# A change to a kernel

A Trainium2 kernel in Tile. Each change is traced through the code before it is run; then its result is given, and at the end why.

## The inputs

From the reference program:

~~~python
D_MODEL = 1024
BATCH = 1
SEQ = 128
DEPTH = 1
DEC_BATCH = 1
DEC_SEQ = 1024
PAST_LEN = 128
GRID_W = 64
HEAD_DIM = 64
ATTN_WIDTH = D_MODEL // 2
N_Q_HEADS = ATTN_WIDTH // HEAD_DIM
N_KV_HEADS = N_Q_HEADS // 4
KV_GROUP = N_Q_HEADS // N_KV_HEADS
AXIS_DIM = HEAD_DIM // 2
ROPE_THETA = 10000.0
ATTN_SCALE = HEAD_DIM ** -0.5
Q_BLOCK = 128
MLSTM_WIDTH = D_MODEL - ATTN_WIDTH
MLSTM_HEADS = 4
MLSTM_DK = MLSTM_WIDTH // MLSTM_HEADS
MLSTM_DV = MLSTM_DK
CHUNK = 128
D_FF = -(-8 * D_MODEL // (3 * 256)) * 256
EPS = 1e-6
F32 = jnp.float32
SPLIT_WIDTHS = [N_Q_HEADS * HEAD_DIM, N_KV_HEADS * HEAD_DIM, N_KV_HEADS * HEAD_DIM,
                MLSTM_WIDTH, MLSTM_WIDTH, MLSTM_WIDTH, MLSTM_WIDTH, 4 * MLSTM_HEADS]
N_IN = sum(SPLIT_WIDTHS)
SPLIT_POINTS = [int(v) for v in np.cumsum(SPLIT_WIDTHS)[:-1]]
kernel_name = 'hybrid_gqa_mlstm_diffusion_step'
_drawn_inputs = setup_inputs
def setup_inputs(seed: int = 0) -> dict:
    key = jax.random.key(seed)
    ks = jax.random.split(key, 24)
    nrm = lambda k, shape, s=1.0: jax.random.normal(k, shape, F32) * s
    base_gate = jnp.array([0.0, 1.0, 0.0, 1.0], F32)[:, None] * jnp.linspace(3.0, 6.0, MLSTM_HEADS, dtype=F32)[None, :]
    return {
        'x_prompt': nrm(ks[0], (BATCH, SEQ, D_MODEL)),
        'x_sample': nrm(ks[1], (DEC_BATCH, DEC_SEQ, D_MODEL)),
        'cache_k': nrm(ks[2], (DEC_BATCH, DEPTH, PAST_LEN, N_KV_HEADS, HEAD_DIM)),
        'cache_v': nrm(ks[3], (DEC_BATCH, DEPTH, PAST_LEN, N_KV_HEADS, HEAD_DIM)),
        'state_C': nrm(ks[4], (DEC_BATCH, DEPTH, 2, MLSTM_HEADS, MLSTM_DK, MLSTM_DV), 0.1),
        'state_n': nrm(ks[5], (DEC_BATCH, DEPTH, 2, MLSTM_HEADS, MLSTM_DK), 0.1),
        'state_m': nrm(ks[6], (DEC_BATCH, DEPTH, 2, MLSTM_HEADS), 0.5),
        'c': nrm(ks[7], (DEC_BATCH, D_MODEL)),
        'c_ctx': nrm(ks[8], (D_MODEL,)),
        'w_ada': nrm(ks[9], (DEPTH, D_MODEL, 6 * D_MODEL), 0.5 * D_MODEL ** -0.5),
        'b_ada': nrm(ks[10], (DEPTH, 6 * D_MODEL), 0.02),
        'norm1_w': 1.0 + nrm(ks[11], (DEPTH, D_MODEL), 0.05),
        'w_in': nrm(ks[12], (DEPTH, D_MODEL, N_IN), D_MODEL ** -0.5),
        'gate_bias': base_gate + nrm(ks[13], (DEPTH, 4, MLSTM_HEADS), 0.1),
        'q_norm_w': 1.0 + nrm(ks[14], (DEPTH, HEAD_DIM), 0.05),
        'k_norm_w': 1.0 + nrm(ks[15], (DEPTH, HEAD_DIM), 0.05),
        'mlstm_norm_w': 1.0 + nrm(ks[16], (DEPTH, MLSTM_WIDTH), 0.05),
        'w_out': nrm(ks[17], (DEPTH, D_MODEL, D_MODEL), D_MODEL ** -0.5),
        'norm2_w': 1.0 + nrm(ks[18], (DEPTH, D_MODEL), 0.05),
        'w_gu': nrm(ks[19], (DEPTH, D_MODEL, 2 * D_FF), D_MODEL ** -0.5),
        'w_down': nrm(ks[20], (DEPTH, D_FF, D_MODEL), D_FF ** -0.5),
        'final_norm_w': 1.0 + nrm(ks[21], (D_MODEL,), 0.05),
    }
def setup_inputs(seed=0):
    import zlib
    import numpy as np
    out = dict(_drawn_inputs(seed))
    spreads = {}
    factors = {'cache_k': 8.0,
     'cache_v': 8.0,
     'state_C': 8.0,
     'state_n': 8.0,
     'state_m': 8.0,
     'q_norm_w': 8.0,
     'mlstm_norm_w': 8.0,
     'norm2_w': 3.832}
    for name, (base, spread) in spreads.items():
        noise = np.random.default_rng([zlib.crc32(name.encode()), seed]).standard_normal(out[name].shape)
        drawn = base * np.exp(spread * noise) if base else spread * noise
        out[name] = __import__('jax').numpy.asarray(drawn.astype(out[name].dtype))
    for name, factor in factors.items():
        out[name] = (out[name] * factor).astype(out[name].dtype)
    return out
~~~

## The kernel

This version passes the check below. Parts that the changes do not touch are left out, as marked.

~~~python
import math
from contextlib import ExitStack
import concourse.bass as bass
import concourse.tile as tile
from concourse import mybir
from concourse._compat import with_exitstack
F32 = mybir.dt.float32
F32R = mybir.dt.float32r
F16 = mybir.dt.float16
BF16 = mybir.dt.bfloat16
I32 = mybir.dt.int32
AF = mybir.ActivationFunctionType
ALU = mybir.AluOpType
AX = mybir.AxisListType
PSUM = bass.MemoryType.PSUM
DRAM = bass.MemoryType.DRAM
P = 128
D = 1024
KD = D // P
NB = 9
NBL = 8
TOK = NB * P
NQ = 8
NKV = 2
HD = 64
NH = 4
N_IN = 2832
D_FF = 2816
NF = D_FF // P
EPS = 1e-6
CB = 3
NCH = NB // CB
CT = CB * P
GROUPS = [(0, 4), (4, 4), (8, 4), (12, 5), (17, 5)]
LAST = [(0, 5), (5, 5), (10, 4), (14, 4), (18, 4)]
PAIRS = [(0, 1), (2, 3), (4,), (5, 6), (7, 8)]
QFIRST = [(0, 1), (2,), (3,)]
QREST = [(4,), (5,), (6,), (7,), (8,)]
@with_exitstack
def hybrid_step(ctx: ExitStack, tc: tile.TileContext, I: dict, O: dict):
    nc = tc.nc
    mm = nc.tensor.matmul
# ... lines 43 to 47 left out
    def nm(s):
        uid[0] += 1
        return f"{s}_{uid[0]}"
    def weave(main, side, n_main, n_side):
        due = 0.0
        for _ in main:
            due += n_side / n_main
            while due >= 1.0:
                next(side, None)
                due -= 1.0
    def emit(gen):
        for _ in gen:
            pass
    def chain(*gens):
        for g in gens:
            for v in g:
                yield v
    def xrow(b):
        if b == 0:
            return I["x_prompt"][0]
        return I["x_sample"][0, (b - 1) * P : b * P, :]
    def yrow(b):
        if b == 0:
            return O["y_prompt"][0]
        return O["y_sample"][0, (b - 1) * P : b * P, :]
# ... lines 73 to 77 left out
    cp = ctx.enter_context(tc.tile_pool(name="cp", bufs=1, reuse_waits="tile"))
    wp = ctx.enter_context(tc.tile_pool(name="wp", bufs=1, reuse_waits="tile"))
    drp = ctx.enter_context(tc.tile_pool(name="drp", bufs=1, space=DRAM, reuse_waits="tile"))
    es_b = ExitStack()
    psum = {"mm": es_b.enter_context(tc.tile_pool(name="pB", bufs=4, space=PSUM, reuse_waits="tile"))}
    def bank():
        return psum["mm"].tile([P, 512], F32, name=nm("mm"), tag="mm")
    q_d = [drp.tile([P, 512], F32, name=f"q_d{b}") for b in range(NB)]
    hm_d = drp.tile([TOK, 512], F32, name="hm_d")
    g_d = drp.tile([2, 2, D], F32, name="g_d")
    x1_d = [drp.tile([P, D], F32, name=f"x1_d{i}") for i in range(CB)]
    ident = cp.tile([P, P], F32, name="ident")
    dma(ident, I["k_ident"])
    def transpose(out, in_, n=P):
        nc.tensor.transpose(out, in_, ident[:n, :n])
    def bc(ap, axis, shape):
        return ap.unsqueeze(axis).to_broadcast(shape)
    def rsqrt(tp, ss, n, inv, cap=24):
        v = tp.tile([P, cap], F32, name=nm("rv"), tag="rv", bufs=2)[:, :n]
        y = tp.tile([P, cap], F32, name=nm("ry"), tag="ry", bufs=2)[:, :n]
        t = tp.tile([P, cap], F32, name=nm("rt"), tag="rt", bufs=2)[:, :n]
        h = tp.tile([P, cap], I32, name=nm("rh"), tag="rh", bufs=2)[:, :n]
# ... lines 100 to 102 left out
        for _ in range(3):
# ... lines 104 to 107 left out
    def sub(out, full, hi, eng):
        (dve if eng == "dve" else pool).tensor_tensor(out=out, in0=full, in1=hi, op=ALU.subtract)
    lo_count = [0]
    def load_piece(srcs, shape, dve_every=3):
        a, b = shape
        n = a * b
        def view(t):
            return t[:, :n].rearrange("p (a b) -> p a b", b=b)
        raw = wp.tile([P, 1024], F32, name=nm("raw"), tag="raw", bufs=2)
        hi = wp.tile([P, 1024], F32R, name=nm("whi"), tag="whi", bufs=5)
        lo = wp.tile([P, 1024], F32R, name=nm("wlo"), tag="wlo", bufs=5)
# ... lines 119 to 121 left out
        lo_count[0] += 1
        sub(lo[:, :n], raw[:, :n], hi[:, :n].bitcast(F32), "dve" if lo_count[0] % dve_every == 0 else "pool")
        return view(hi), view(lo)
    full_view = lambda v: v
    scale1 = cp.tile([P, KD, 2], F32, name="scale1")
    shift1 = cp.tile([P, KD, 2], F32, name="shift1")
    scale2 = cp.tile([P, KD, 2], F32, name="scale2")
    shift2 = cp.tile([P, KD, 2], F32, name="shift2")
    sil = cp.tile([P, KD, 2], F32, name="sil")
    bcol = cp.tile([P, 48], F32, name="bcol")
    ncol = cp.tile([P, 16], F32, name="ncol")
    vsc = cp.tile([P, 4], F32, name="vsc")
    es_a = ExitStack()
    pA = es_a.enter_context(tc.tile_pool(name="pA", bufs=4, space=PSUM, reuse_waits="tile"))
    def bankA():
        return pA.tile([P, 512], F32, name=nm("wi"), tag="wi")
    es1 = ExitStack()
    gp = es1.enter_context(tc.tile_pool(name="gp", bufs=1, reuse_waits="tile"))
    QT = gp.tile([P, 4, P], F32, name="QT")
    NM3 = gp.tile([P, 2, P], BF16, name="NM3")
    decb = gp.tile([P, P], F32, name="decb")
    maskb = gp.tile([P, 2, P], BF16, name="maskb")
    identb = gp.tile([P, P], BF16, name="identb")
    selb = gp.tile([P, 36], BF16, name="selb")
    es0 = ExitStack()
    p0 = es0.enter_context(tc.tile_pool(name="p0", bufs=1, reuse_waits="tile"))
    es_w = ExitStack()
    awp = es_w.enter_context(tc.tile_pool(name="awp", bufs=1, side="right", reuse_waits="tile"))
    crow = p0.tile([16, P], F32, name="crow")
    nc.scalar.dma_start(crow[0:8, :], I["c_ctx"].rearrange("(k p) -> k p", p=P))
    nc.scalar.dma_start(crow[8:16, :], I["c"][0].rearrange("(k p) -> k p", p=P))
    brow = p0.tile([48, P], F32, name="brow")
    nc.scalar.dma_start(brow, I["b_ada"][0].rearrange("(k p) -> k p", p=P))
    nrow = p0.tile([16, P], F32, name="nrow")
# ... lines 156 to 158 left out
    for n in range(2):
        for k in range(KD):
            aw = awp.tile([P, D], F32, name=f"aw0_{n}_{k}")
# ... lines 162 to 164 left out
    for b in range(NB):
        x_t = p0.tile([P, D], F32, name=f"x{b}")
# ... lines 167 to 170 left out
    cT = p0.tile([P, 16], F32, name="cT")
# ... lines 172 to 177 left out
    thc = p0.tile([P, 16], F32, name="thc")
# ... lines 179 to 183 left out
    def cols_from_rows(out, n, j, r2):
        ps = bank()
        for k in range(4):
            transpose(ps[:, 2 * k : 2 * k + 2], r2[:, k * P : (k + 1) * P], 2)
        dve.tensor_tensor(out=out[:, 4 * j : 4 * j + 4, :], in0=ps[:, 0:8].rearrange("p (k c) -> p k c", c=2),
                          in1=bc(bcol[:, n * KD + 4 * j : n * KD + 4 * j + 4], 2, [P, 4, 2]), op=ALU.add)
    def finish_scale(out, w0):
        dve.tensor_scalar(out=out, in0=out, scalar1=1.0, scalar2=None, op0=ALU.add)
        dve.tensor_tensor(out=out, in0=out, in1=bc(ncol[:, w0 : w0 + KD], 2, [P, KD, 2]), op=ALU.mult)
    for n, out in ((0, shift1), (1, scale1)):
# ... lines 194 to 197 left out
        for j in range(2):
            r2 = p0.tile([2, 512], F32, name=nm("r20"), tag="r20", bufs=2)
# ... lines 200 to 203 left out
    hp = ctx.enter_context(tc.tile_pool(name="hp", bufs=1, side="right", reuse_waits="tile"))
    hTh = [hp.tile([P, KD, CT], F32R, name=f"hTh{c}", tag=f"b{2 * c}") for c in range(NCH)]
    hTl = [hp.tile([P, KD, CT], F32R, name=f"hTl{c}", tag=f"b{2 * c + 1}") for c in range(NCH)]
    es_h = ExitStack()
    kvp = es_h.enter_context(tc.tile_pool(name="kvp", bufs=1, side="right", reuse_waits="tile"))
    kall = kvp.tile([P, 10, NKV, HD], F32, name="kall")
    vall = kvp.tile([P, 10, NKV, HD], F32, name="vall")
    G = kvp.tile([P, 2, P], F32, name="G")
    gbias = kvp.tile([P, 16], F32, name="gbias")
    for c in range(NCH):
        ssx = p0.tile([P, CB], F32, name=f"ssx{c}")
        for i in range(CB):
            jk = p0.tile([P, D], BF16, name=nm("jk"), tag="jk", bufs=2)
            act(jk, xs[c * CB + i], AF.Square, accum_out=ssx[:, i : i + 1])
        rs = rsqrt(p0, ssx, CB, 1.0 / D)
        for i in range(CB):
            b = c * CB + i
            cnd = 0 if b == 0 else 1
            act(xs[b], xs[b], AF.Copy, scale=rs[:, i : i + 1])
            for half in range(2):
                ps = bank()
                for j in range(4):
                    k = half * 4 + j
                    transpose(ps[:, j * P : (j + 1) * P], xs[b][:, k * P : (k + 1) * P])
                full = p0.tile([P, 4, P], F32, name=nm("full"), tag="full", bufs=3)
                for j in range(4):
                    k = half * 4 + j
                    dve.tensor_scalar(
                        out=full[:, j, :], in0=ps[:, j * P : (j + 1) * P],
                        scalar1=scale1[:, k, cnd : cnd + 1], scalar2=shift1[:, k, cnd : cnd + 1],
                        op0=ALU.mult, op1=ALU.add)
                hi = hTh[c][:, half * 4 : half * 4 + 4, i * P : (i + 1) * P]
                if half == 0:
                    nc.scalar.copy(hi, full)
                else:
                    dve.tensor_copy(hi, full)
                sub(hTl[c][:, half * 4 : half * 4 + 4, i * P : (i + 1) * P], full, hi.bitcast(F32), "pool")
    es0.close()
    ones2 = cp.tile([P, 2, 2], F32R, name="ones2")
    onesf = cp.tile([P, 2, 2], F32, name="onesf")
# ... lines 244 to 247 left out
    def ada_rest(adp):
        def a2(dt=F32):
            return adp.tile([P, 512], dt, name=nm("a2"), tag="a2", bufs=5)
        for n in (2, 3, 4, 5):
            for j in range(2):
                accs = [adp.tile([P, 512], F32, name=nm("acc"), tag=f"acc{c}", bufs=1) for c in range(2)]
                lo = n * D + j * 512
                for k in range(KD):
                    aw = a2()
                    dma(aw, w_ada[k * P : (k + 1) * P, lo : lo + 512])
                    if k == 0:
                        act(accs[0], aw, AF.Copy, scale=sil[:, k, 0:1])
                        dve.tensor_scalar(out=accs[1], in0=aw, scalar1=sil[:, k, 1:2], scalar2=None, op0=ALU.mult)
                    else:
                        pr = a2()
                        act(pr, aw, AF.Copy, scale=sil[:, k, 0:1])
# ... lines 264 to 277 left out
                if n in (3, 4):
                    dve.tensor_copy(r2, ps[0:2, :])
                    cols_from_rows(shift2 if n == 3 else scale2, n, j, r2)
                else:
                    b2 = a2()[0:2, :]
                    dma(b2, I["b_ada"][0:1, lo : lo + 512].to_broadcast([2, 512]))
                    dve.tensor_tensor(out=r2, in0=ps[0:2, :], in1=b2, op=ALU.add)
                    if n == 5:
                        dve.tensor_scalar(out=r2, in0=r2, scalar1=0.5, scalar2=None, op0=ALU.mult)
                    dma(g_d[0 if n == 2 else 1, :, j * 512 : (j + 1) * 512], r2)
            if n == 4:
                finish_scale(scale2, KD)
            yield
    def linear_tok(pieces, c0, n, evac, groups=PAIRS, new=bankA):
        for grp in groups:
            banks = [new() for _ in grp]
            for k in range(KD):
# ... lines 295 to 317 left out
    def evac_kvg(b, ps):
        bi = 9 if b == 0 else b - 1
        nc.scalar.copy(kall[:, bi], ps[:, 0:128].rearrange("p (h d) -> p h d", d=HD))
        nc.scalar.copy(vall[:, bi], ps[:, 128:256].rearrange("p (h d) -> p h d", d=HD))
        dve.tensor_tensor(
            out=Gv[:, :, :, 4 * b : 4 * b + 4],
            in0=ps[:, 256:272].rearrange("p (d t h) -> p d t h", d=2, t=2),
            in1=gbias.rearrange("p (d t h) -> p d t h", d=2, t=2), op=ALU.add)
    emit(linear_tok(kvg, 0, 272, evac_kvg))
    def gate_work(mlp):
        def g1(name, dt=F32, rows=P):
            return mlp.tile([P, P + 1], dt, name=name, tag="cs", bufs=18)[0:rows, 0:P]
# ... lines 330 to 371 left out
        for _ in range(10):
# ... lines 373 to 376 left out
        be, ae = g1("be", rows=1), g1("ae", rows=1)
# ... lines 378 to 385 left out
        def blk(t, d, lo, hi):
            return t[:, d * 64 + 4 * lo : d * 64 + 4 * hi]
        def blkh(t, d, h):
            v = t[:, d * 64 : d * 64 + 36].rearrange("p (b h) -> p b h", h=4)[:, 1:9, h]
            return v if d == 0 else v[:, ::-1]
        dve.tensor_copy(blk(d0, 0, 2, 9), blk(be, 0, 1, 8))
        dve.tensor_copy(blk(d0, 1, 1, 8), blk(be, 1, 2, 9))
# ... lines 393 to 407 left out
        for _ in range(8):
# ... lines 409 to 419 left out
        NM = g1("NM")
# ... lines 421 to 434 left out
        for _ in range(6):
# ... lines 436 to 441 left out
    def square_pieces(src):
        return [load_piece([(full_view, src[2 * j * P : (2 * j + 2) * P, :].rearrange("(a p) n -> p a n", p=P))], (2, 512))
                for j in range(4)]
    def norm_rope(qp, cc, ss, x, nb, nh, w, rb):
        skip = nb - (rb[1] - rb[0])
        n = nb * nh
        sq = qp.tile([P, 1024], F32, name=nm("nr0"), tag="nr0", bufs=1)[:, 0 : n * HD].rearrange("p (h d) -> p h d", d=HD)
        xf = x.rearrange("p b h d -> p (b h) d")
        act(sq, xf, AF.Square)
        ssum = qp.tile([P, 20], F32, name=nm("nrs"), tag="nrs", bufs=2)[:, :n]
# ... lines 452 to 458 left out
        t2 = qp.tile([P, 1024], F32, name=nm("nr1"), tag="nr0", bufs=1)[:, 0 : n * HD].rearrange("p (b h d) -> p b h d", b=nb, d=HD)
        for i, b in enumerate(range(rb[0], rb[1])):
            s4 = ss[:, b, :].rearrange("p (a f) -> p a f", a=2)
            x4 = x[:, skip + i].rearrange("p h (a f) -> p h a f", a=2)
            t4 = t2[:, skip + i].rearrange("p h (a f) -> p h a f", a=2)
            for f in range(2):
                dve.tensor_tensor(
# ... lines 466 to 470 left out
        pool.tensor_tensor(out=x[:, skip:], in0=x[:, skip:], in1=bc(cc[:, rb[0] : rb[1], :], 2, [P, m, nh, HD]), op=ALU.mult)
        dve.tensor_tensor(out=x[:, skip:], in0=x[:, skip:], in1=t2[:, skip:], op=ALU.add)
    def k_work(qp, cc, ss, kw):
        norm_rope(qp, cc, ss, kall[:, 9:10], 1, NKV, kw, (0, 0))
# ... lines 475 to 480 left out
        qone = qp.tile([1, P], F32, name="qone")
        dve.memset(qone, 1.0)
        vm = qp.tile([P, 4], F32, name="vm")
        dve.tensor_reduce(out=vm[:, 0:1], in_=vall, axis=AX.XYZ, op=ALU.max, apply_absolute_value=True)
        for _ in range(3):
# ... lines 486 to 488 left out
        v1 = qp.tile([1, 4], F32, name="v1")
# ... lines 490 to 494 left out
        for _ in range(4):
# ... lines 496 to 500 left out
    def evac_q(qp, cc, ss, qw):
        held = {}
        def evac(b, ps):
            grp = next(g for g in QFIRST + QREST if b in g)
            if b == grp[0]:
                held["t"] = qp.tile([P, 2, NQ, HD], F32, name=nm("qraw"), tag="qraw", bufs=2)
            qr = held["t"]
            nc.scalar.copy(qr[:, b - grp[0]], ps.rearrange("p (h d) -> p h d", d=HD))
            if b == grp[-1]:
                nb = len(grp)
                norm_rope(qp, cc, ss, qr[:, 0:nb], nb, NQ, qw, (max(grp[0], 1) - 1, grp[-1]))
                for i, bb in enumerate(grp):
                    dma(q_d[bb], qr[:, i].rearrange("p h d -> p (h d)"))
        return evac
    mlp = es1.enter_context(tc.tile_pool(name="mlp", bufs=1, reuse_waits="tile"))
    mwh = mlp.tile([P, 512], F32, name="mwh")
    dma(mwh, I["mlstm_norm_w"][0:1, :].to_broadcast([P, 512]))
    dve.tensor_scalar(out=mwh, in0=mwh, scalar1=0.5, scalar2=None, op0=ALU.mult)
    def qcol(i, d, b, h):
        c = d * 64 + b * 4 + h
        return QT[:, i, c : c + 1]
    MB = 9
    def head_pieces(h):
        pieces = []
        for j in range(4):
            rows = w_in[2 * j * P : (2 * j + 2) * P, 768:2816].rearrange("(a p) (t g n) -> p a t g n", p=P, t=4, g=NH)
            pieces.append(load_piece(
                [((lambda v, a=a: v[:, a, :].rearrange("p (t n) -> p t n", t=4)), rows[:, a, :, h, :]) for a in range(2)],
                (2, 512)))
        return pieces
    def head_project(h, st):
# ... lines 532 to 534 left out
        def evac(b, ps):
            kt = mlp.tile([P, P], F32, name=nm("kt"), tag="kt", bufs=MB)
            act(kt, ps[:, 0:P], AF.Copy, scale=P ** -0.5)
            va = mlp.tile([P, P + 1], F32, name=nm("va"), tag="va", bufs=MB)
            dve.tensor_copy(va[:, 0:P], ps[:, P : 2 * P])
            pool.memset(va[:, P : P + 1], 1.0)
            th = mlp.tile([P, P], F32, name=nm("th"), tag="th", bufs=2)
            act(th, ps[:, 2 * P : 3 * P], AF.Tanh, scale=0.5)
            so = mlp.tile([P, P], F32, name=nm("so"), tag="so", bufs=MB)
# ... lines 544 to 546 left out
            kT = mlp.tile([P, P], F32, name=nm("kT"), tag="kT", bufs=MB)
            nc.scalar.copy(kT, pt[:, 0:P])
            st["b"][b] = (kT, kt, va, so)
        def q_group(cs):
# ... lines 551 to 558 left out
            for ps, c in zip(banks, cs):
                qT = mlp.tile([P, CT], F32, name=nm("qT"), tag="qTm", bufs=2 * NCH)
                dve.tensor_copy(qT, ps[:, 0:CT])
                st["q"][c] = qT
        yield from q_group((0, 1))
        yield from q_group((2,))
        yield from linear_tok(pieces, P, 3 * P, evac)
    def head_mlstm(h, st):
        blocks = st["b"]
        states = {}
        for d in range(2):
            order = list(range(1, NB)) if d == 0 else list(range(NBL, 0, -1))
            c0 = mlp.tile([P, P + 1], F32, name=nm("cs"), tag="cs", bufs=18)
            dma(c0[:, 0:P], I["state_C"][0, 0, d, h])
            dma(c0[:, P : P + 1], I["state_n"][0, 0, d, h].rearrange("(p o) -> p o", o=1))
            states[d, order[0]] = c0
            def weighted(b):
                wv = mlp.tile([P, P + 1], F32, name=nm("wv"), tag="wv", bufs=2)
                dve.tensor_scalar(out=wv, in0=blocks[b][2], scalar1=qcol(1, d, b, h), scalar2=None, op0=ALU.mult)
                return wv
# ... lines 579 to 581 left out
            for j, b in enumerate(seq):
# ... lines 583 to 587 left out
                cn = mlp.tile([P, P + 1], F32, name=nm("cs"), tag="cs", bufs=18)
                if b == 0:
                    dve.tensor_copy(cn, pc[:, 0 : P + 1])
                    dma(O["new_state_C"][0, 0, d, h], cn[:, 0:P])
                    dma(O["new_state_n"][0, 0, d, h].rearrange("(p o) -> p o", o=1), cn[:, P : P + 1])
                else:
                    col = d * 64 + b * 4 + h
                    dve.scalar_tensor_tensor(out=cn, in0=states[d, b], scalar=decb[:, col : col + 1], in1=pc[:, 0 : P + 1],
# ... lines 596 to 598 left out
        hm = mlp.tile([P, NB, P], F32, name=nm("hm"), tag="hm", bufs=1)
        ssh = mlp.tile([P, NB], F32, name=nm("ssh"), tag="ssh", bufs=1)
        def weights(b):
# ... lines 602 to 607 left out
            dt = mlp.tile([P, 2, P], F32, name=nm("dt"), tag="dt", bufs=2)
            for d in range(2):
                act(dt[:, d], pd[:, (d + 1) * P : (d + 2) * P], AF.Exp, bias=qcol(0, d, b, h))
            sd = mlp.tile([P, 2, P], F32, name=nm("sd"), tag="sd", bufs=2)
# ... lines 612 to 615 left out
        for b in range(NB):
            qTb, sd = ahead.pop(0)
            _, _, va, so = blocks[b]
            nu = mlp.tile([P, 2, P + 1], F32, name=nm("nu"), tag="nu", bufs=2)
# ... lines 620 to 622 left out
            if b > 0:
# ... lines 624 to 626 left out
                it = mlp.tile([P, 2, P + 1], F32, name=nm("it"), tag="it", bufs=1)
# ... lines 628 to 634 left out
            if b > 0:
                dve.tensor_tensor(out=nu, in0=pnv, in1=it, op=ALU.add)
            else:
                dve.tensor_copy(nu, pnv)
            dn = mlp.tile([P, 2], F32, name=nm("dn"), tag="dn", bufs=3)
# ... lines 640 to 647 left out
            jk = mlp.tile([P, P], BF16, name=nm("jkh"), tag="jkh", bufs=1)
# ... lines 649 to 655 left out
    def beside(*sides):
        due = [0.0] * len(sides)
        while True:
            for i, (g, rate) in enumerate(sides):
                due[i] += rate
                while due[i] >= 1.0:
                    next(g, None)
                    due[i] -= 1.0
            yield
    es_r = ExitStack()
    ada = ada_rest(es_r.enter_context(tc.tile_pool(name="adp", bufs=1, side="right", reuse_waits="tile")))
    sts = [{} for _ in range(NH)]
    gates = gate_work(mlp)
    weave(head_project(0, sts[0]), beside((gates, 0.55), (ada, 0.4)), 56, 56)
    emit(gates)
    scan = head_mlstm(0, sts[0])
    weave(head_project(1, sts[1]), beside((scan, 1.1), (ada, 0.4)), 56, 56)
    emit(scan)
    scan = head_mlstm(1, sts[1])
    weave(head_project(2, sts[2]), beside((scan, 1.1), (ada, 0.55)), 56, 56)
    emit(scan)
    emit(ada)
    es_r.close()
    es_r = ExitStack()
    qp = es_r.enter_context(tc.tile_pool(name="qp", bufs=1, side="right", reuse_waits="tile"))
    qw = qp.tile([P, HD], F32, name="qw")
    kw = qp.tile([P, HD], F32, name="kw")
# ... lines 683 to 685 left out
    def tables(w):
        cc = qp.tile([P, NBL, HD], F32, name=nm("cc"), tag="cc")
        ss = qp.tile([P, NBL, HD], F32, name=nm("ss"), tag="ss")
        dma(cc, I["k_cos"].rearrange("(b p) d -> p b d", p=P))
        dma(ss, I["k_sin"].rearrange("(b p) d -> p b d", p=P))
        pool.tensor_tensor(out=cc, in0=cc, in1=bc(w, 1, [P, NBL, HD]), op=ALU.mult)
        s5 = ss.rearrange("p b (a g f) -> p b a g f", a=2, g=2)
        w4 = w.rearrange("p (a g f) -> p a g f", a=2, g=2)
        for g in range(2):
            pool.tensor_tensor(out=s5[:, :, :, g], in0=s5[:, :, :, g], in1=bc(w4[:, :, 1 - g], 1, [P, NBL, 2, 16]), op=ALU.mult)
        return cc, ss
    cc, ss = tables(kw)
    kwork = k_work(qp, cc, ss, kw)
    scan = head_mlstm(2, sts[2])
    weave(head_project(3, sts[3]), beside((scan, 1.1), (kwork, 0.3)), 56, 56)
    emit(scan)
    emit(kwork)
    scan = head_mlstm(3, sts[3])
    cc, ss = tables(qw)
    w_q = square_pieces(w_in[:, 0:512])
    ev_q = evac_q(qp, cc, ss, qw)
    weave(linear_tok(w_q, 0, 512, ev_q, QFIRST), scan, 24, 66)
    emit(scan)
    es1.close()
    es_a.close()
    es_b.close()
    big = [hp.tile([P, KD * CT], F32R, name=f"kst{kv}", tag=f"b{kv}") for kv in range(NKV)]
# ... lines 713 to 731 left out
    ap = ctx.enter_context(tc.tile_pool(name="ap", bufs=1, reuse_waits="tile"))
    ap2 = ctx.enter_context(tc.tile_pool(name="ap2", bufs=1, reuse_waits="tile"))
    es_b = ExitStack()
    psum["mm"] = es_b.enter_context(tc.tile_pool(name="pB0", bufs=2, space=PSUM, reuse_waits="tile"))
    psum["S"] = es_b.enter_context(tc.tile_pool(name="pS0", bufs=2, space=PSUM, reuse_waits="tile"))
    psum["po"] = None
    vs = ap.tile([P, 10, NKV, 2, HD], F16, name="vs")
# ... lines 739 to 743 left out
    def attention(c, oT, done):
        late = []
        for i in range(CB):
            b = c * CB + i
            nk = 1 if b == 0 else NB
            qr = ap.tile([P, NQ, HD], F32, name=nm("qr"), tag="qr", bufs=1)
            nc.scalar.dma_start(qr.rearrange("p h d -> p (h d)"), q_d[b])
            qT = ap.tile([P, NQ, P], F32R, name=nm("qT"), tag="qT", bufs=1)
# ... lines 752 to 763 left out
            for h in range(NQ):
                kv = h // 4
                if h % 2 == 0:
                    phT = ap2.tile([P, 2, NB, P], F16, name=nm("phT"), tag="phT", bufs=2)
                    plT = ap2.tile([P, 2, NB, P], F16, name=nm("plT"), tag="plT", bufs=2)
                pr = ap2.tile([P, 3, CT], F32, name=nm("pr"), tag="pr", bufs=2)
                ph = ap2.tile([P, 3, CT], F16, name=nm("ph"), tag="ph", bufs=2)
                pl = ap2.tile([P, 3, CT], F16, name=nm("pl"), tag="pl", bufs=2)
                st = ap.tile([P, 4], F32, name=nm("st"), tag="st", bufs=4)
                if b == 0:
                    prv, phv, plv = pr[:, 0:1, 0:P], ph[:, 0:1, 0:P], pl[:, 0:1, 0:P]
                    parts, w, c0 = 1, P, NB * P
                else:
                    prv, phv, plv = pr, ph, pl
                    parts, w, c0 = 3, CT, 0
                S = psum["S"].tile([P, 3, 512], F32, name=nm("S"), tag="S")
                for n in range(parts):
                    for t in range(2):
                        mm(S[:, n, 0:w], qT[:, h, :], kst[kv][:, t, c0 + n * w : c0 + (n + 1) * w], start=(t == 0), stop=(t == 1))
                Sv = S[:, 0:parts, 0:w]
                dve.tensor_reduce(out=st[:, 0:1], in_=Sv, axis=AX.XY, op=ALU.max, negate=True)
                act(prv, Sv, AF.Exp, bias=st[:, 0:1], accum_out=st[:, 1:2])
                dve.reciprocal(st[:, 2:3], st[:, 1:2])
                dve.tensor_scalar(out=st[:, 3:4], in0=st[:, 2:3], scalar1=2.0 ** 14, scalar2=None, op0=ALU.mult)
                act(prv, prv, AF.Copy, scale=st[:, 3:4])
                dve.tensor_copy(phv, prv)
                sub(plv, prv, phv, "pool")
                dma_t = nc.sync.dma_start_transpose
                dma_t(phT[:, h % 2, 0:nk, :], phv.rearrange("p a b -> p (a b)"))
                dma_t(plT[:, h % 2, 0:nk, :], plv.rearrange("p a b -> p (a b)"))
                yield
                if late and h % 2 == 1:
                    late.pop()()
                    yield
                if h % 2 == 1:
                    def values(phT=phT, plT=plT, kv=kv, nk=nk, b=b, i=i, j=h // 2):
                        po = psum["po"].tile([P, 512], F32, name=nm("po"), tag="po") if psum["po"] else bank()
                        for n in range(nk):
                            vi = 9 if b == 0 else n
                            v = vs[:, vi, kv].rearrange("p t d -> p (t d)")
                            mm(po[:, 0:256], v, phT[:, :, n, :], start=(n == 0), stop=False)
                            mm(po[:, 0:256], v, plT[:, :, n, :], start=False, stop=(n == nk - 1))
                        ol = ap2.tile([64, 256], F32, name=nm("ol"), tag="ol", bufs=1)
                        act(ol, po[64:128, 0:256], AF.Copy, scale=vsc[64:128, 1:2])
                        for g in range(2):
                            dve.scalar_tensor_tensor(out=oT[64 * g : 64 * g + 64, j, i * P : (i + 1) * P],
                                                     in0=po[0:64, g * P : (g + 1) * P], scalar=vsc[0:64, 1:2],
                                                     in1=ol[:, g * P : (g + 1) * P], op0=ALU.mult, op1=ALU.add)
                        if j == 3:
                            done.add(i)
                    late.append(values)
        late.pop()()
        yield
    def new_oT():
        return ap2.tile([P, 4, CT], F32, name=nm("oT"), tag="oT", bufs=1)
    oT = new_oT()
    done = set()
    att = attention(0, oT, done)
    weave(linear_tok(w_q, 0, 512, ev_q, QREST, bank), chain(key_stacks(), att), 40, 11)
    es_r.close()
    es_h.close()
    ft = ctx.enter_context(tc.tile_pool(name="ft", bufs=1, side="right", reuse_waits="tile"))
    fp = ctx.enter_context(tc.tile_pool(name="fp", bufs=1, side="right", reuse_waits="tile"))
    def a_tiles():
        return (hp.tile([P, KD, CT], F32R, name=nm("aTh"), tag="b2"),
                hp.tile([P, KD, CT], F32R, name=nm("aTl"), tag="b3"))
    def new_x1(c):
        x1 = hp.tile([P, CB, D], F32, name=nm("x1"), tag=f"b{4 + c % 2}")
        for i in range(CB):
            dma(x1[:, i, :], xrow(c * CB + i) if c < 2 else x1_d[i])
        return [x1[:, i, :] for i in range(CB)]
    def gate_bc(idx, c, n):
        cs = slice(n * 512, (n + 1) * 512)
        gl = ft.tile([P, 512], F32, name=nm("gl"), tag="gl", bufs=1)
        dma(gl, g_d[idx, 1:2, cs].to_broadcast([P, 512]))
        if c > 0:
            return lambda b: gl
        gx = ft.tile([P, 512], F32, name=nm("gx"), tag="gx", bufs=1)
        dma(gx, g_d[idx, 0:1, cs].to_broadcast([P, 512]))
        return lambda b: gx if b == 0 else gl
    def t2():
        return ft.tile([P, 512], F32, name=nm("t2"), tag="t2", bufs=3)
    def add_gated(x1, ps, g, n):
        cs = slice(n * 512, (n + 1) * 512)
        t = t2()
        dve.tensor_tensor(out=t, in0=ps, in1=g, op=ALU.mult)
        dve.tensor_tensor(out=x1[:, cs], in0=x1[:, cs], in1=t, op=ALU.add)
    def three_blocks(lhs, pieces, nk, done):
        for grp in ((0,), (1, 2)):
            banks = [bank() for _ in grp]
            for k in range(nk):
                wh, wl = pieces[k // 2]
                for ps, i in zip(banks, grp):
                    ah, al = lhs(k, i)
                    mm(ps, ah, wh[:, k % 2, :], start=(k == 0), stop=False)
                    mm(ps, ah, wl[:, k % 2, :], start=False, stop=False)
                    mm(ps, al, wh[:, k % 2, :], start=False, stop=(k == nk - 1))
                if k % 2 == 1:
                    yield
            for ps, i in zip(banks, grp):
                done(i, ps)
    def out_pieces(half):
        ws = []
        for n in range(2):
            pieces = []
            for j in range(2):
                r0 = half * 512 + 2 * j * P
                rows = w_out[r0 : r0 + 2 * P, n * 512 : (n + 1) * 512].rearrange("(a p) n -> p a n", p=P)
                pieces.append(load_piece([(full_view, rows)], (2, 512)))
            ws.append(pieces)
        return ws
    def out_gates():
        gs = []
        for n in range(2):
            gl = ft.tile([P, 512], F32, name=nm("gl"), tag=("gl", "gx")[n], bufs=1)
            dma(gl, g_d[0, 1:2, n * 512 : (n + 1) * 512].to_broadcast([P, 512]))
            gs.append(gl)
        return gs
    def out_block(ws, n, th, tl):
        ps = bank()
        for k in range(4):
            wh, wl = ws[n][k // 2]
            mm(ps, th[:, k], wh[:, k % 2, :], start=(k == 0), stop=False)
            mm(ps, th[:, k], wl[:, k % 2, :], start=False, stop=False)
            mm(ps, tl[:, k], wh[:, k % 2, :], start=False, stop=(k == 3))
        return ps
    def prefill(x1s, gs, gx):
        ath, atl = a_tiles()
        ws = out_pieces(1)
        def load_hm(b):
            if b == NB:
                return None
            hm = t2()
            dma(hm, hm_d[b * P : (b + 1) * P, :])
            return hm
        ahead = load_hm(0)
        for b in range(NB):
            c, i = divmod(b, CB)
            s = b % 6
            th, tl = (t[:, s // 3 * 4 : s // 3 * 4 + 4, s % 3 * P : (s % 3 + 1) * P] for t in (ath, atl))
            hm, ahead = ahead, load_hm(b + 1)
            ps = bank()
            for j in range(4):
                transpose(ps[:, j * P : (j + 1) * P], hm[:, j * P : (j + 1) * P])
            psv = ps.rearrange("p (j x) -> p j x", j=4)
            nc.scalar.copy(th, psv)
            sub(tl, psv, th.bitcast(F32), "dve")
            yield
            for n in range(2):
                cs = slice(n * 512, (n + 1) * 512)
                ps = out_block(ws, n, th, tl)
                g = gx[n] if b == 0 else gs[n]
                if c < 2:
                    add_gated(x1s[c][i], ps, g, n)
                else:
                    xt = t2()
                    dma(xt, xrow(b)[:, cs])
                    t = t2()
                    dve.tensor_tensor(out=t, in0=ps, in1=g, op=ALU.mult)
                    dve.tensor_tensor(out=xt, in0=xt, in1=t, op=ALU.add)
                    dma(x1_d[i][:, cs], xt)
                yield
    def attn_out(c, a, oT, gs, gx=None, ready=None, then=None):
        ws = None
        x1 = a["x1"]
        a["rs"] = []
        for i in range(CB):
            while ready is not None and i not in ready:
                yield False
            b = c * CB + i
            if gx is None and i != 1:
                t = ap.tile([P, NQ, P], F32R, name=nm("mx"), tag="qT", bufs=1)
                th, tl = t[:, 0:4], t[:, 4:8]
            else:
                th, tl = mix_spare
            o = oT[:, :, i * P : (i + 1) * P]
            nc.scalar.copy(th, o)
            sub(tl, o, th.bitcast(F32), "dve")
            yield True
            ws = ws or out_pieces(0)
            for n in range(2):
                ps = out_block(ws, n, th, tl)
                add_gated(x1[i], ps, gx[n] if b == 0 else gs[n], n)
                yield True
            a["rs"].append(stats(x1, i))
            if then is not None and i > 0:
                yield from then(i - 1)
        if then is not None:
            yield from then(CB - 1)
    def stats(x1, i):
        s1 = fp.tile([P, 1], F32, name=nm("s1"), tag="s1", bufs=3)
        jk = ft.tile([P, D], BF16, name=nm("jk"), tag="t2", bufs=3)
        act(jk, x1[i], AF.Square, accum_out=s1)
        return rsqrt(fp, s1, 1, 1.0 / D, 1)
    def norm2(c, a, i):
        x1 = a["x1"][i]
        if "h2" not in a:
            a["h2"] = a_tiles()
        th, tl = a["h2"]
        r = a["rs"][i]
        cnd = 0 if c * CB + i == 0 else 1
        for half in range(2):
            y = t2()
            act(y, x1[:, half * 512 : (half + 1) * 512], AF.Copy, scale=r)
            ps = bank()
            for j in range(4):
                transpose(ps[:, j * P : (j + 1) * P], y[:, j * P : (j + 1) * P])
            full = fp.tile([P, 4, P], F32, name=nm("fl"), tag="fl", bufs=1)
            for j in range(4):
                k = half * 4 + j
                dve.tensor_scalar(
                    out=full[:, j, :], in0=ps[:, j * P : (j + 1) * P],
                    scalar1=scale2[:, k, cnd : cnd + 1], scalar2=shift2[:, k, cnd : cnd + 1],
                    op0=ALU.mult, op1=ALU.add)
            oh = th[:, half * 4 : half * 4 + 4, i * P : (i + 1) * P]
            nc.scalar.copy(oh, full)
            sub(tl[:, half * 4 : half * 4 + 4, i * P : (i + 1) * P], full, oh.bitcast(F32), "dve")
            yield True
    def gate_up(a, f0, nf):
        th, tl = a["h2"]
        acts = a["act"] = []
        for f in range(f0, f0 + nf):
            pg, pu = bank(), bank()
            for off, ps in ((0, pg), (D_FF, pu)):
                src = w_gu[:, off + f * P : off + (f + 1) * P].rearrange("(k p) n -> p k n", p=P)
                wh, wl = load_piece([(full_view, src)], (KD, P))
                for k in range(KD):
                    mm(ps[:, 0:CT], wh[:, k, :], th[:, k, :], start=(k == 0), stop=False)
                    mm(ps[:, 0:CT], wh[:, k, :], tl[:, k, :], start=False, stop=False)
                    mm(ps[:, 0:CT], wl[:, k, :], th[:, k, :], start=False, stop=(k == KD - 1))
                yield
            tn = fp.tile([P, CT], F32, name=nm("tn"), tag="tn", bufs=2)
            act(tn, pg[:, 0:CT], AF.Tanh, scale=0.5)
            dve.scalar_tensor_tensor(out=tn, in0=tn, scalar=1.0, in1=pu[:, 0:CT], op0=ALU.add, op1=ALU.mult)
            dve.tensor_tensor(out=tn, in0=tn, in1=pg[:, 0:CT], op=ALU.mult)
            hl = fp.tile([P, 2, CT], F32R, name=nm("hl"), tag="hl", bufs=5)
            ah, al = hl[:, 0], hl[:, 1]
            nc.scalar.copy(ah, tn)
            sub(al, tn, ah.bitcast(F32), "pool")
            acts.append((ah, al))
    def down(c, a, f0, nf, n):
        g = gate_bc(1, c, n)
        acts = a["act"]
        pieces = []
        for j in range(0, nf, 2):
            m = min(2, nf - j)
            rows = w_down[(f0 + j) * P : (f0 + j + m) * P, n * 512 : (n + 1) * 512].rearrange("(a p) n -> p a n", p=P)
            pieces.append(load_piece([(full_view, rows)], (m, 512)))
        yield from three_blocks(
            lambda k, i: (acts[k][0][:, i * P : (i + 1) * P], acts[k][1][:, i * P : (i + 1) * P]),
            pieces, nf, lambda i, ps: add_gated(a["x1"][i], ps, g(c * CB + i), n))
    def finish(c, a):
        x1 = a["x1"]
        fw = []
        for n in range(2):
            fw.append(ft.tile([P, 512], F32, name=nm("fw"), tag=("gl", "gx")[n], bufs=1))
            dma(fw[n], I["final_norm_w"][n * 512 : (n + 1) * 512].rearrange("(o n) -> o n", o=1).to_broadcast([P, 512]))
        for i in range(CB):
            r = stats(x1, i)
            for n in range(2):
                v = x1[i][:, n * 512 : (n + 1) * 512]
                dve.scalar_tensor_tensor(out=v, in0=v, scalar=r, in1=fw[n], op0=ALU.mult, op1=ALU.mult)
            dma(yrow(c * CB + i), x1[i])
            yield
    def down_last(c, a, f0, nf):
        gs, ws = [], []
        for n in range(2):
            pieces = []
            for j in range(0, nf, 2):
                rows = w_down[(f0 + j) * P : (f0 + j + 2) * P, n * 512 : (n + 1) * 512].rearrange("(a p) n -> p a n", p=P)
                pieces.append(load_piece([(full_view, rows)], (2, 512)))
            ws.append(pieces)
            gl = ft.tile([P, 512], F32, name=nm("gl"), tag=("gl", "gx")[n], bufs=1)
            dma(gl, g_d[1, 1:2, n * 512 : (n + 1) * 512].to_broadcast([P, 512]))
            gs.append(gl)
        for i in range(CB):
            sl = slice(i * P, (i + 1) * P)
            for n in range(2):
                ps = bank()
                for k in range(nf):
                    wh, wl = ws[n][k // 2]
                    ah, al = a["act"][k][0][:, sl], a["act"][k][1][:, sl]
                    mm(ps, ah, wh[:, k % 2, :], start=(k == 0), stop=False)
                    mm(ps, ah, wl[:, k % 2, :], start=False, stop=False)
                    mm(ps, al, wh[:, k % 2, :], start=False, stop=(k == nf - 1))
                cs = slice(n * 512, (n + 1) * 512)
                t = t2()
                dve.tensor_tensor(out=t, in0=ps, in1=gs[n], op=ALU.mult)
                dve.tensor_tensor(out=a["x1"][i][:, cs], in0=a["x1"][i][:, cs], in1=t, op=ALU.add)
            yield
    cur, nxt = {}, {}
    cur["x1"], nxt["x1"] = new_x1(0), new_x1(1)
    gs = out_gates()
    gx = []
    gx_all = wp.tile([P, D], F32, name="gx_all", tag="raw", bufs=2)
    dma(gx_all, g_d[0, 0:1, :].to_broadcast([P, D]))
    for n in range(2):
        gx.append(gx_all[:, n * 512 : (n + 1) * 512])
    oT0 = oT
    side = chain(prefill((cur["x1"], nxt["x1"]), gs, gx),
                 attn_out(0, cur, oT0, gs, gx, done, lambda i: norm2(0, cur, i)))
    for k, _ in enumerate(att):
        for _ in range(1):
            if next(side, None) is False:
                break
    es_b.close()
    for name, bufs in (("mm", 4), ("po", 1), ("S", 1)):
        psum[name] = ctx.enter_context(tc.tile_pool(name="p3" + name, bufs=bufs, space=PSUM, reuse_waits="tile"))
    while len(cur.get("rs", ())) < CB:
        next(side)
    oT = new_oT()
    att = attention(1, oT, set())
    for _ in side:
        next(att)
    for c in range(NCH):
        if c + 1 < NCH:
            weave(chain(*[chain(gate_up(cur, f0, nf), down(c, cur, f0, nf, 0), down(c, cur, f0, nf, 1)) for f0, nf in GROUPS[:-1]]),
                  att, 66, 44)
            emit(att)
            emit(attn_out(c + 1, nxt, oT, out_gates()))
            f0, nf = GROUPS[-1]
            emit(gate_up(cur, f0, nf))
            n2 = chain(*[norm2(c + 1, nxt, i) for i in range(CB)])
            weave(chain(down(c, cur, f0, nf, 0), down(c, cur, f0, nf, 1)), n2, 8, 6)
            emit(n2)
            emit(finish(c, cur))
            if c + 2 < NCH:
                oT = new_oT()
                att = attention(c + 2, oT, set())
                cur, nxt = nxt, {"x1": new_x1(c + 2)}
            else:
                cur = nxt
        else:
            for f0, nf in LAST[:-1]:
                emit(chain(gate_up(cur, f0, nf), down(c, cur, f0, nf, 0), down(c, cur, f0, nf, 1)))
            emit(gate_up(cur, *LAST[-1]))
            fin = finish(c, cur)
            for _ in down_last(c, cur, *LAST[-1]):
                next(fin, None)
TC_OPTS = dict(schedule_with_timeline_sim=True)
_INS = ["x_prompt", "x_sample", "cache_k", "cache_v", "state_C", "state_n", "state_m", "c", "c_ctx",
        "w_ada", "b_ada", "norm1_w", "w_in", "gate_bias", "q_norm_w", "k_norm_w", "mlstm_norm_w",
        "w_out", "norm2_w", "w_gu", "w_down", "final_norm_w"]
_OUTS = [("y_prompt", (1, 128, 1024)), ("y_sample", (1, 1024, 1024)), ("new_cache_k", (1, 1, 128, 2, 64)),
         ("new_cache_v", (1, 1, 128, 2, 64)), ("new_state_C", (1, 1, 2, 4, 128, 128)),
         ("new_state_n", (1, 1, 2, 4, 128)), ("new_state_m", (1, 1, 2, 4))]
def _constants():
    import numpy as np
    f = np.float32
    i = np.arange(P)
    neg = f(-1.0e30)
    mask = np.stack([np.where(i[:, None] <= i[None, :], f(0), neg), np.where(i[:, None] >= i[None, :], f(0), neg)])
    t = np.arange(NBL * P)
    grid = 64
    inv = np.power(f(10000.0), -np.arange(0, 32, 2, dtype=f) / f(32)).astype(f)
    cos, sin = [], []
    for ids in (t // grid, t % grid):
        ang = ids.astype(f)[:, None] * inv
        cos.append(np.concatenate([np.cos(ang), np.cos(ang)], 1))
        sin.append(np.concatenate([-np.sin(ang), np.sin(ang)], 1))
    sel = np.zeros((P, 36), f)
    sel[np.arange(108), np.arange(108) % 36] = 1.0
    return {"k_sel": sel, "k_ident": np.eye(P, dtype=f), "k_mask": mask.astype(f),
            "k_cos": np.concatenate(cos, 1).astype(f), "k_sin": np.concatenate(sin, 1).astype(f)}
def kernel(**inputs):
    import numpy as _np
    import concourse.bacc as _bacc
    from concourse.bass_utils import run_bass_kernel_spmd as _run
    nc = _bacc.Bacc("TRN2", target_bir_lowering=False, num_devices=1)
    arrays, ins, outs = {}, {}, {}
    host = {n: inputs[n] for n in _INS}
    host.update(_constants())
    for name, a in host.items():
        a = _np.ascontiguousarray(a)
        arrays[f"in_{name}_dram"] = a
        ins[name] = nc.dram_tensor(f"in_{name}_dram", a.shape, mybir.dt.from_np(a.dtype), kind="ExternalInput").ap()
    for name, shape in _OUTS:
        outs[name] = nc.dram_tensor(f"out_{name}_dram", shape, F32, kind="ExternalOutput").ap()
    with tile.TileContext(nc, **TC_OPTS) as tc:
        hybrid_step(tc, ins, outs)
    r = _run(nc, [arrays], core_ids=[0])
    return tuple(r.results[0][f"out_{name}_dram"] for name, _ in _OUTS)
~~~

## The check

Each version is built for the chip and then run in the instruction-level simulator with its race detector on. The run must end, and the outputs must be finite and agree with the reference within bounds. A version can fail by a data race, a semaphore race, a deadlock, NaN or inf, wrong values, a read of memory that it has not written, or a refusal by the build. The simulator fills memory that was never written with NaN and refuses most reads of bytes that still belong to an earlier tile. Tile gives a tile its slot at its first write; tiles of one tag take their slots in the order in which the code first writes them, while other ready work may be reordered; a deadlock over slots is found when the kernel is built.

## Change 1, to the kernel above

~~~diff
--- before.py
+++ after.py
@@ -963,7 +963,7 @@
         r = a["rs"][i]
         cnd = 0 if c * CB + i == 0 else 1
         for half in range(2):
-            y = t2()
+            y = t2() if half else fp.tile([P, 512], F32, name=nm("y"), tag="y", bufs=1)
             act(y, x1[:, half * 512 : (half + 1) * 512], AF.Copy, scale=r)
             ps = bank()
             for j in range(4):
@@ -1075,10 +1075,24 @@
     att = attention(1, oT, set())
     for _ in side:
         next(att)
+    def groups(c, a, lst):
+        for f0, nf in lst:
+            yield from gate_up(a, f0, nf)
+            yield from down(c, a, f0, nf, 0)
+            yield from down(c, a, f0, nf, 1)
+    def previous(c, a):
+        if c > 0:
+            yield from finish(c - 1, a["prev"])
+        if c == 1:
+            a["next"]["x1"] = new_x1(2)
+            yield
+    cur["next"] = nxt
     for c in range(NCH):
         if c + 1 < NCH:
-            weave(chain(*[chain(gate_up(cur, f0, nf), down(c, cur, f0, nf, 0), down(c, cur, f0, nf, 1)) for f0, nf in GROUPS[:-1]]),
-                  att, 66, 44)
+            main = groups(c, cur, GROUPS[:-1])
+            for _ in range(4):
+                next(main)
+            weave(main, chain(previous(c, cur), att), 62, 44)
             emit(att)
             emit(attn_out(c + 1, nxt, oT, out_gates()))
             f0, nf = GROUPS[-1]
@@ -1086,16 +1100,18 @@
             n2 = chain(*[norm2(c + 1, nxt, i) for i in range(CB)])
             weave(chain(down(c, cur, f0, nf, 0), down(c, cur, f0, nf, 1)), n2, 8, 6)
             emit(n2)
-            emit(finish(c, cur))
             if c + 2 < NCH:
                 oT = new_oT()
                 att = attention(c + 2, oT, set())
-                cur, nxt = nxt, {"x1": new_x1(c + 2)}
-            else:
-                cur = nxt
+            nxt["prev"] = cur
+            cur = nxt
+            nxt = cur["next"] = {}
         else:
-            for f0, nf in LAST[:-1]:
-                emit(chain(gate_up(cur, f0, nf), down(c, cur, f0, nf, 0), down(c, cur, f0, nf, 1)))
+            main = groups(c, cur, LAST[:-1])
+            for _ in range(4):
+                next(main)
+            weave(main, previous(c, cur), 12, 3)
+            emit(main)
             emit(gate_up(cur, *LAST[-1]))
             fin = finish(c, cur)
             for _ in down_last(c, cur, *LAST[-1]):
~~~

### Trace

1. Hunks in order.
- `norm2`: the half 0 `y` moves from `t2()` (pool `ft`, tag `t2`, bufs 3) to a new tag `y` in `fp` (bufs 1, 2048 B per partition).
- New generators: `groups` (gate_up, down 0, down 1 per group) and `previous` (finish of chunk c-1, and at c == 1 `new_x1(2)`). `cur["next"] = nxt` is set.
- Loop, c < 2: four steps of `main` first, then `weave(main, chain(previous(c, cur), att), 62, 44)`.
- Chunk end: `emit(finish(c, cur))` is removed, and the links `prev` and `next` are set.
- Last chunk: four steps of `main`, then `weave(main, previous(c, cur), 12, 3)`, then `emit(main)`.

2. Does the new `y` tag fit, and is it legal? Visible bytes per partition, small tiles rounded up to 32 B:
- hp: 6 × 12288 = 73728.
- ft: gl 2048 + gx 2048 + t2 6144 = 10240.
- fp: s1 96, rsqrt tags 256, fl 2048, tn 3072, hl 15360, y 2048 = 22880.
- wp: 2 × 4096 + 10 × 4096 = 49152.
- ap: vs 5120, qr 2048, qT 4096, st 128 = 11392.
- ap2: phT 9216, plT 9216, pr 9216, ph 4608, pl 4608, ol 1024, oT 6144 = 44032.
- cp: about 1184.

The sum is 212608. The Trainium skill's SBUF page gives about 208 KiB usable, about 212,800 B, so about 200 B remain on the printed tiles. Lines 713 to 731, 739 to 743 and 752 to 763 are left out and may hold more, so the total cannot be completed. No refusal is shown. The operand itself is an F32 SBUF tile written by ScalarE and read by the PE transpose, which is legal. All of `y` is written by `act` before the transposes read it.

3. Do the dictionary links resolve? At c=0, `cur["next"]` is the chunk 1 dict. At the end of c=0, `nxt["prev"] = cur`, `cur` becomes chunk 1, and `nxt = cur["next"] = {}`. At c=1, `previous` runs `finish(0, a["prev"])` and then stores `new_x1(2)` in `a["next"]`, which is the same object as `nxt`. `attn_out(2, nxt, ...)` reads `a["x1"]` later. The side has received about 44 steps by then and `previous` needs only 4 or so, so the key exists. At c=2, `prev` is chunk 1. `new_x1(2)` uses tag `b4`, held by chunk 0's x1, and is traced after `finish(0)` ends, so that slot can be released.

4. Do the counts agree? For GROUPS[:-1], gate_up yields 2 × 17 = 34. Each down yields 2 × 2 = 4, so the four groups give 32. That is 66, less 4, which is 62, as written. For LAST[:-1] the total is 36 + 32 = 68, less 4, which is 64. The arguments 12 and 3 set only a rate of 0.25, and `weave` still runs all of `main`.

5. `finish` now holds `fw[0]` in tag `gl` and `fw[1]` in tag `gx`, bufs 1 each, across its yields. `down` writes a new `gl` through `gate_bc`. Can these block each other at c=1? The rate is 44/62 = 0.7097. After the four early steps, m1 to m4 are gate_up yields 5 to 8 (nf 4). Side steps fall after m2 (finish i=0), m3 (i=1) and m5 (i=2). At m5 `down` has traced its `gl` DMA and the k=0,1 matmuls only. Its first `add_gated`, with its `t2()`, comes at m7. So finish i=2, whose `stats` takes `jk` from tag `t2`, precedes every down `t2` in code order. The `gl` DMA waits for `fw[0]`, and finish i=2 waits for nothing of that down. This closes at c=1.

6. The same question at c=2. The first group of LAST is (0, 5), so gate_up yields 10 times. Four steps are taken early. m1 to m6 are yields 5 to 10. The side advances each time 0.25 accumulates to 1, so after m4, m8 and m12.
- After m4: finish(1) writes `fw[0]` (tag `gl`) and `fw[1]` (tag `gx`), and does i=0.
- m7: gate_up ends; `down(2, a, 0, 5, 0)` runs `gate_bc`, which writes a new `gl`; first yield at k=1.
- m8: k=3 yield; then finish i=1.
- m9: k=4, then `done(0, ps)` calls `add_gated`: `t = t2()` and `dve.tensor_tensor(out=t, in0=ps, in1=g, op=ALU.mult)`, with g the new `gl`.
- m11: the done calls for blocks 1 and 2 take two further `t2` tiles. `down` n=1 then requests another `gl`.
- After m12: finish i=2 runs `stats`, with `jk = ft.tile([P, D], BF16, name=nm("jk"), tag="t2", bufs=3)`.

7. Could the scheduler move finish i=2 ahead of those writes? Tiles of one tag get their first writes in code order, so `jk` of i=2 follows the three `t` tiles of down. The first `t` reads `gl`. That `gl` needs the only slot of its tag, held by `fw[0]` until its last reader. That reader is finish i=2, n=0: `dve.scalar_tensor_tensor(out=v, in0=v, scalar=r, in1=fw[n], ...)`. Its `r` comes from `stats(x1, 2)`, whose `act(jk, ..., accum_out=s1)` is the first write of `jk`. The chain is therefore: jk after t, t after gl, gl after the release of fw[0], release after r, r after jk. It is a cycle. The three buffers of `t2` do not help, because the order of first writes alone closes it and the first `t` can never be written.

8. Remaining places. `norm2` woven with the last down finishes each `y` within one step, and three_blocks holds at most two of four `mm` banks, so no cycle appears there. The last `finish(2)` beside `down_last` is not altered by the diff.

9. Ranking: the slot cycle of steps 6 and 7 follows from the printed lines and does not depend on timing. It is met when the kernel is built. The narrow SBUF total is only a possibility, resting on lines left out. The dictionary links, the counts and the c=1 weave closed. The forecast is a deadlock over tags `gl` and `t2` in the last chunk's weave.

Verdict before the run: it deadlocks (chance of passing: 5 in 100).

### Result

The version deadlocked.

~~~text
DeadlockException: Deadlock detected!
Tile gl_3197_15807 (needed by I-15808, InstDMACopy from kernel.py::1037) is waiting for a slot of tag 'gx' of pool 'ft' (bufs=1); all of that tag's slots are held by fw_2867_13908.
Tile gl_2886_14008 (needed by I-14009, InstDMACopy from kernel.py::838) is waiting for a slot of tag 'gl' of pool 'ft' (bufs=1); all of that tag's slots are held by fw_2866_13906.
Tile mm_2926_14168 (needed by I-14170, InstMatmult from kernel.py::858) is waiting for a slot of tag 'mm' of pool 'p3mm' (bufs=4); all of that tag's slots are held by mm_2896_14028, mm_2904_14069, mm_2905_14070, mm_2918_14127.
Tile raw_2952_14346 (needed by I-14349, InstDMACopy from kernel.py::120) is waiting for a slot of tag 'raw' of pool 'wp' (bufs=2); all of that tag's slots are held by raw_2942_14277, raw_2945_14307.
Tile whi_2943_14278 (needed by I-14281, InstTensorCopy from kernel.py::121) is waiting for a slot of tag 'whi' of pool 'wp' (bufs=5); all of that tag's slots are held by whi_2910_14110, whi_2913_14116, whi_2916_14122, whi_2933_14209, whi_2936_14239.
If the tiles on a line above must be live at the same time, raise bufs= for their tag or give some of them another tag.
  line 1158, in kernel: with tile.TileContext(nc, **TC_OPTS) as tc:
~~~

## Trying a fix

Steps 6 and 7 found it: gl_2886 (line 838, `gate_bc`) waits for tag gl, held by fw_2866. gl_3197 (line 1037, `down_last`) waits for tag gx, held by fw_2867. The mm, raw and whi lines are tiles queued behind. Finish must end before the first down.

~~~diff
--- before.py
+++ after.py
@@ -1111,5 +1111,5 @@
             for _ in range(4):
                 next(main)
-            weave(main, previous(c, cur), 12, 3)
+            weave(main, previous(c, cur), 6, 3)
             emit(main)
             emit(gate_up(cur, *LAST[-1]))
~~~

The rate becomes exactly 0.5, so the three finish steps follow m2, m4 and m6. The first down starts in m7, so every `jk` precedes its `t` tiles and every reader of `fw` is already traced when its `gl` is requested. No tile is added and the weave still drains `main`. Step 5 holds for c=1, and `down_last` is unchanged. What remains is a fault that the deadlock hid, such as a race or one in left-out lines. Chance of passing: 88 in 100.

The patched version passed the check.

The run confirms that ending `finish` before the first `down` of the last chunk removes the deadlock, and no hidden fault showed; the patched version was not run on a chip. The patch cures the fault and keeps the weave. It gives up the spread of `finish` beside the first `down` there. The try's "Finish must end before the first down" is stricter than the rule: at c == 1 the last step of `finish` comes at m5, after that `down` has placed its `gl`, and it is enough that its `jk` precedes the first `t` at m7. The order rests on the rates: at c == 1 it holds through `62, 44`, so a changed rate or group size needs a recount.

## Why change 1 failed

The rule that decides the case is given with the check: tiles of one tag are first written in code order. It orders `jk` behind the `t` tiles of `down` although tag `t2` has three buffers. Before the change, `emit(finish(c, cur))` traced all three blocks whole at the end of a chunk, so no `down` could place its tiles between two blocks of `finish`.

On a chip. The build stops while the instructions are being ordered, so no program exists and nothing reaches a chip.

The trace in hindsight. The forecast was right. Steps 6 and 7 decided it, and their main-step counts match the ids in the message.

Step 5 is false in "its `gl` DMA and the k=0,1 matmuls only": `down` has by then also traced two `load_piece` calls; its closing still holds.

Step 8 is false in "holds at most two of four `mm` banks" once a reader stalls: the message shows one call holding three, `mm_2896`, `mm_2904` and `mm_2905`.

Step 2's open doubt about space is settled: the patched version keeps the `y` tag and builds. Its sum of 212608 rechecks for the printed tiles; what the left-out lines add is not shown.

To carry over. When a generator that keeps tiles live across its yields, as here in tags of one buffer, is woven with another that uses the same tags, write the first-write order of every shared tag and look for a cycle between tags, even where one has spare buffers.
